# Gate-block stores to DRAM: which engine issues them, and their place in the dense-U loop

A Trainium2 kernel in raw Bass, reviewed for correctness before it was run.

## The reference

~~~python
import jax, jax.numpy as jnp
from jax import lax
import numpy as np
D_MODEL = 1024
BATCH = 1
SEQ = 512
DEPTH = 1
DEC_BATCH = 8
DEC_SEQ = 8
PAST_LEN = 1024
PAGE_SIZE = 128
MIX_DIM = D_MODEL
ATTN_DIM = MIX_DIM // 2
CONV_CH = MIX_DIM - ATTN_DIM
HEAD_DIM = 64
N_HEADS = ATTN_DIM // HEAD_DIM
N_KV_HEADS = 2
GQA_GROUP = N_HEADS // N_KV_HEADS
KV_DIM = N_KV_HEADS * HEAD_DIM
WINDOW = 128
ATTN_BLOCK = WINDOW
CONV_WIDTH = 31
IN_DIM = ATTN_DIM + 2 * KV_DIM + 2 * CONV_CH
SPLITS = [ATTN_DIM, ATTN_DIM + KV_DIM, ATTN_DIM + 2 * KV_DIM, ATTN_DIM + 2 * KV_DIM + CONV_CH]
PEER_HEADS = 8
N_KEYS = 128
N_EXPERTS = N_KEYS * N_KEYS
PEER_TOPK = 16
PEER_QDIM = 256
PEER_HALF = PEER_QDIM // 2
PEER_CHUNK = 128
EPS = 1e-6
NEG = -1e30
kernel_name = "hymba_swa_sink_conformer_peer_step"
def rms_norm(x, g):
    xf = x.astype(jnp.float32)
    y = xf * lax.rsqrt(jnp.mean(xf * xf, axis=-1, keepdims=True) + EPS)
    return (y * g.astype(jnp.float32)).astype(x.dtype)
def layer_norm(x, g, b):
    xf = x.astype(jnp.float32)
    mu = jnp.mean(xf, axis=-1, keepdims=True)
    var = jnp.mean(jnp.square(xf - mu), axis=-1, keepdims=True)
    y = (xf - mu) * lax.rsqrt(var + EPS)
    return (y * g.astype(jnp.float32) + b.astype(jnp.float32)).astype(x.dtype)
def _project(xn, w_in, q_g, k_g):
    lead = xn.shape[:-1]
    z = xn @ w_in
    q, k, v, val, gate = jnp.split(z, SPLITS, axis=-1)
    q = rms_norm(q.reshape(*lead, N_KV_HEADS, GQA_GROUP, HEAD_DIM), q_g)
    k = rms_norm(k.reshape(*lead, N_KV_HEADS, HEAD_DIM), k_g)
    v = v.reshape(*lead, N_KV_HEADS, HEAD_DIM)
    glu = val * jax.nn.sigmoid(gate)
    return q, k, v, glu
def _sink_attend(q, k, v, mask, sinks):
    s = jnp.einsum('...qkgd,...skd->...kgqs', q, k).astype(jnp.float32) * (HEAD_DIM ** -0.5)
    s = jnp.where(mask, s, NEG)
    sink = sinks.astype(jnp.float32).reshape(N_KV_HEADS, GQA_GROUP, 1, 1)
    m = jnp.maximum(jnp.max(s, axis=-1, keepdims=True), sink)
    p = jnp.exp(s - m)
    p = p / (jnp.sum(p, axis=-1, keepdims=True) + jnp.exp(sink - m))
    return jnp.einsum('...kgqs,...skd->...qkgd', p.astype(v.dtype), v)
def _attn_prompt(q, k, v, sinks):
    B, T = q.shape[0], q.shape[1]
    nb = T // ATTN_BLOCK
    qb = q.reshape(B, nb, ATTN_BLOCK, N_KV_HEADS, GQA_GROUP, HEAD_DIM)
    kb = k.reshape(B, nb, ATTN_BLOCK, N_KV_HEADS, HEAD_DIM)
    vb = v.reshape(B, nb, ATTN_BLOCK, N_KV_HEADS, HEAD_DIM)
    prev = lambda t: jnp.concatenate([jnp.zeros_like(t[:, :1]), t[:, :-1]], axis=1)
    kk = jnp.concatenate([prev(kb), kb], axis=2)
    vv = jnp.concatenate([prev(vb), vb], axis=2)
    start = jnp.arange(nb)[:, None, None] * ATTN_BLOCK
    qpos = start + jnp.arange(ATTN_BLOCK)[None, :, None]
    kpos = start + jnp.arange(2 * ATTN_BLOCK)[None, None, :] - ATTN_BLOCK
    mask = (kpos <= qpos) & (kpos > qpos - WINDOW) & (kpos >= 0)
    o = _sink_attend(qb, kk, vv, mask[:, None, None], sinks)
    return o.reshape(B, T, ATTN_DIM)
def _attn_sample(q, k, v, ck, cv, sinks):
    Bd, S = q.shape[0], q.shape[1]
    wb = ck.shape[1]
    kk = jnp.concatenate([ck, k], axis=1)
    vv = jnp.concatenate([cv, v], axis=1)
    qpos = PAST_LEN + jnp.arange(S)[:, None]
    kpos = PAST_LEN - wb + jnp.arange(wb + S)[None, :]
    mask = (kpos <= qpos) & (kpos > qpos - WINDOW)
    o = _sink_attend(q, kk, vv, mask, sinks)
    return o.reshape(Bd, S, ATTN_DIM), kk[:, -wb:], vv[:, -wb:]
def _conv_module(u_padded, w, b, ln_g, ln_b, pw):
    c = lax.conv_general_dilated(u_padded, w[:, None, :], window_strides=(1,), padding='VALID',
                                 dimension_numbers=('NWC', 'WIO', 'NWC'),
                                 feature_group_count=CONV_CH) + b
    return jax.nn.silu(layer_norm(c, ln_g, ln_b)) @ pw
def _merge(a, c, ga, gc, w_out):
    return jnp.concatenate([rms_norm(a, ga), rms_norm(c, gc)], axis=-1) @ w_out
def _peer(xn, wq, keys, u, v):
    lead = xn.shape[:-1]
    xt = xn.reshape(-1, D_MODEL)
    T = xt.shape[0]
    q = (xt @ wq).reshape(T, PEER_HEADS, 2, PEER_HALF).astype(jnp.float32)
    s = jnp.einsum('thpd,hpnd->thpn', q, keys.astype(jnp.float32))
    ts, ti = lax.top_k(s, PEER_TOPK)
    cand_s = (ts[:, :, 0, :, None] + ts[:, :, 1, None, :]).reshape(T, PEER_HEADS, PEER_TOPK * PEER_TOPK)
    cand_i = (ti[:, :, 0, :, None] * N_KEYS + ti[:, :, 1, None, :]).reshape(T, PEER_HEADS, PEER_TOPK * PEER_TOPK)
    best_s, pos = lax.top_k(cand_s, PEER_TOPK)
    idx = jnp.take_along_axis(cand_i, pos, axis=-1)
    gate = jax.nn.softmax(best_s, axis=-1).astype(xn.dtype)
    n_chunks = -(-T // PEER_CHUNK)
    pad = n_chunks * PEER_CHUNK - T
    xc = jnp.pad(xt, ((0, pad), (0, 0))).reshape(n_chunks, PEER_CHUNK, D_MODEL)
    ic = jnp.pad(idx, ((0, pad), (0, 0), (0, 0))).reshape(n_chunks, PEER_CHUNK, PEER_HEADS, PEER_TOPK)
    gc = jnp.pad(gate, ((0, pad), (0, 0), (0, 0))).reshape(n_chunks, PEER_CHUNK, PEER_HEADS, PEER_TOPK)
    def block(args):
        xb, ib, gb = args
        hu = jnp.einsum('chkd,cd->chk', jnp.take(u, ib, axis=0), xb)
        act = jax.nn.gelu(hu, approximate=False) * gb
        return jnp.einsum('chk,chkd->cd', act, jnp.take(v, ib, axis=0))
    out = lax.map(block, (xc, ic, gc)).reshape(-1, D_MODEL)[:T]
    return out.reshape(*lead, D_MODEL)
def setup_inputs(seed: int = 0) -> dict:
    key = jax.random.key(seed)
    ks = jax.random.split(key, 24)
    f32 = jnp.float32
    wbuf = min(WINDOW, PAST_LEN)
    nrm = lambda k, shape, scale: jax.random.normal(k, shape, f32) * scale
    gain = lambda k, shape: 1.0 + 0.02 * jax.random.normal(k, shape, f32)
    return {
        'x_prompt': nrm(ks[0], (BATCH, SEQ, D_MODEL), 1.0),
        'x_sample': nrm(ks[1], (DEC_BATCH, DEC_SEQ, D_MODEL), 1.0),
        'cache_k': nrm(ks[2], (DEPTH, DEC_BATCH, wbuf, N_KV_HEADS, HEAD_DIM), 1.0),
        'cache_v': nrm(ks[3], (DEPTH, DEC_BATCH, wbuf, N_KV_HEADS, HEAD_DIM), 1.0),
        'state_conv': nrm(ks[4], (DEPTH, DEC_BATCH, CONV_WIDTH - 1, CONV_CH), 0.5),
        'norm1_g': gain(ks[5], (DEPTH, D_MODEL)),
        'w_in': nrm(ks[6], (DEPTH, D_MODEL, IN_DIM), D_MODEL ** -0.5),
        'q_norm_g': gain(ks[7], (DEPTH, HEAD_DIM)),
        'k_norm_g': gain(ks[8], (DEPTH, HEAD_DIM)),
        'attn_sinks': nrm(ks[9], (DEPTH, N_HEADS), 0.5),
        'conv_w': nrm(ks[10], (DEPTH, CONV_WIDTH, CONV_CH), CONV_WIDTH ** -0.5),
        'conv_b': nrm(ks[11], (DEPTH, CONV_CH), 0.02),
        'conv_ln_g': gain(ks[12], (DEPTH, CONV_CH)),
        'conv_ln_b': nrm(ks[13], (DEPTH, CONV_CH), 0.02),
        'conv_pw_w': nrm(ks[14], (DEPTH, CONV_CH, CONV_CH), CONV_CH ** -0.5),
        'attn_out_g': gain(ks[15], (DEPTH, ATTN_DIM)),
        'conv_out_g': gain(ks[16], (DEPTH, CONV_CH)),
        'w_out': nrm(ks[17], (DEPTH, MIX_DIM, D_MODEL), MIX_DIM ** -0.5),
        'norm2_g': gain(ks[18], (DEPTH, D_MODEL)),
        'peer_wq': nrm(ks[19], (DEPTH, D_MODEL, PEER_HEADS * PEER_QDIM), D_MODEL ** -0.5),
        'peer_keys': nrm(ks[20], (DEPTH, PEER_HEADS, 2, N_KEYS, PEER_HALF), PEER_HALF ** -0.5),
        'peer_u': nrm(ks[21], (DEPTH, N_EXPERTS, D_MODEL), D_MODEL ** -0.5),
        'peer_v': nrm(ks[22], (DEPTH, N_EXPERTS, D_MODEL), 0.5),
    }
def reference(x_prompt, x_sample, cache_k, cache_v, state_conv, norm1_g, w_in, q_norm_g, k_norm_g,
              attn_sinks, conv_w, conv_b, conv_ln_g, conv_ln_b, conv_pw_w, attn_out_g, conv_out_g,
              w_out, norm2_g, peer_wq, peer_keys, peer_u, peer_v):
    xp, xs = x_prompt, x_sample
    pk, pv, pc, sk, sv, sc = [], [], [], [], [], []
    for l in range(DEPTH):
        xn = rms_norm(xp, norm1_g[l])
        q, k, v, glu = _project(xn, w_in[l], q_norm_g[l], k_norm_g[l])
        a = _attn_prompt(q, k, v, attn_sinks[l])
        zpad = jnp.zeros((xp.shape[0], CONV_WIDTH - 1, CONV_CH), glu.dtype)
        c = _conv_module(jnp.concatenate([zpad, glu], axis=1), conv_w[l], conv_b[l],
                         conv_ln_g[l], conv_ln_b[l], conv_pw_w[l])
        h = xp + _merge(a, c, attn_out_g[l], conv_out_g[l], w_out[l])
        xp = h + _peer(rms_norm(h, norm2_g[l]), peer_wq[l], peer_keys[l], peer_u[l], peer_v[l])
        pk.append(k[:, -WINDOW:])
        pv.append(v[:, -WINDOW:])
        pc.append(glu[:, -(CONV_WIDTH - 1):])
        xn = rms_norm(xs, norm1_g[l])
        q, k, v, glu = _project(xn, w_in[l], q_norm_g[l], k_norm_g[l])
        a, nk, nv = _attn_sample(q, k, v, cache_k[l], cache_v[l], attn_sinks[l])
        u_full = jnp.concatenate([state_conv[l], glu], axis=1)
        c = _conv_module(u_full, conv_w[l], conv_b[l], conv_ln_g[l], conv_ln_b[l], conv_pw_w[l])
        h = xs + _merge(a, c, attn_out_g[l], conv_out_g[l], w_out[l])
        xs = h + _peer(rms_norm(h, norm2_g[l]), peer_wq[l], peer_keys[l], peer_u[l], peer_v[l])
        sk.append(nk)
        sv.append(nv)
        sc.append(u_full[:, -(CONV_WIDTH - 1):])
    return (xp, xs, jnp.stack(pk), jnp.stack(pv), jnp.stack(pc), jnp.stack(sk), jnp.stack(sv), jnp.stack(sc))
_drawn_inputs = setup_inputs
def setup_inputs(seed=0):
    import zlib
    import numpy as np
    out = dict(_drawn_inputs(seed))
    spreads = {}
    factors = {'k_norm_g': 2.861, 'attn_sinks': 3.561, 'conv_ln_b': 2.704}
    for name, (base, spread) in spreads.items():
        noise = np.random.default_rng([zlib.crc32(name.encode()), seed]).standard_normal(out[name].shape)
        drawn = base * np.exp(spread * noise) if base else spread * noise
        out[name] = __import__('jax').numpy.asarray(drawn.astype(out[name].dtype))
    for name, factor in factors.items():
        out[name] = (out[name] * factor).astype(out[name].dtype)
    return out
~~~

## The kernel before

This version passed the check below.

Parts that the change does not touch are left out, as marked.

~~~python
import math
from contextlib import ExitStack
import concourse.bass as bass
from concourse import mybir
ALU = mybir.AluOpType
ACT = mybir.ActivationFunctionType
F32 = mybir.dt.float32
F32R = mybir.dt.float32r
I32 = mybir.dt.int32
U32 = mybir.dt.uint32
BF16 = mybir.dt.bfloat16
AX_X = mybir.AxisListType.X
P = 128
D = 1024
DC = D // P
SEQ = 512
NDB, DS = 8, 8
NS = NDB * DS
T = SEQ + NS
HD = 64
NKV, GQ = 2, 4
NH = NKV * GQ
CC = 4
TAPS = 31
PAD = TAPS - 1
WIN = 128
NEG = -1e30
LOW = -3e38
EPS = 1e-6
PH = 8
NM = 2 * PH
NKEY = 128
TOPK = 16
NPICK = PH * TOPK
NEXP = NKEY * NKEY
RING = 4
HALF = T // 2
DT = 384
GT = T - DT
DTI = DT // P
TA, TB = 3, 4
SLOTS = 7
RAWS = 3
TBLK = 24
NBLK = DT // TBLK
BATCH = 6
ABUF = 3
NBAT = DT // BATCH
JG = 16
NG = NKEY // JG
EP = 4
GL_TILES = (0, 1, 3, 4, 6, 7, 9, 10)
CUTS = ((0, 2, 16), (2, 4, 8), (4, 8, 4), (8, 16, 2))
NCAND = sum((b - a) * n for a, b, n in CUTS)
NROW = 3 * NPICK
UROW = NROW // 2
U_TOP = 17
U_PICK = 15
U_GATE = U_TOP + U_PICK * DTI
U_TAIL = NKEY - 2
U_FIRST = 2
def u_at(b):
    return U_GATE + U_FIRST + b * (U_TAIL - U_GATE - U_FIRST) // NBAT
ROWS_PICK = 21
ROWS_TB = 6
# ... lines 66 to 69 left out
V_ROWS_END = NKEY - 4
def v_rows(n):
    return V_ROW0 + min(n, V_ROWS_END) * (NROW - V_ROW0) // V_ROWS_END
RANKED = (TA, TB, 0, 1, 2)
ROWS_AFTER = {2: TA, 4: TB}
EXP_AFTER = {7: TA, 15: TB} | {U_TOP + U_PICK * _t + 9: _t for _t in range(DTI)}
KEYS_AFTER = {1: TA, 9: TB} | {U_TOP + U_PICK * _t: _t for _t in range(DTI)}
GELU_AFTER = {44: 0}
GELU_IN_V = {13: 1}
A_ORDER = [_m for _i in range(PH) for _m in (_i, _i + PH)]
# ... lines 80 to 82 left out
COLS = {}
# ... lines 84 to 88 left out
NCOL = _at
BLOCKS = ["K", "Q0", "Q1", "Q2", "Q3", "V"]
for _c in range(CC):
    BLOCKS += [f"val{_c}", f"gate{_c}"]
ROW_WO = len(BLOCKS) + 2
# ... lines 94 to 110 left out
CONV_AT = [0, 1, 2, 3, 5, 6, 8]
TAPS_AT = [0, 4, 8, 12, 16, 20, 24, 28, TAPS]
TILES = [(0, 128), (128, 128), (256, 128), (384, 128), (512, 64)]
# ... lines 114 to 139 left out
def hymba_peer(nc, xT_d, wblk_d, cols_d, maskp_d, masks_d, ident_d, ckT_d, cv_d, state_d, keysT_d, u_d, v_d, uT_d,
               gm_d, y_d, pk_d, pv_d, pc_d, sk_d, sv_d, sc_d):
    use = {}
    held = {}
# ... lines 144 to 153 left out
    with ExitStack() as ctx:
        def sb(name, shape, dt=F32):
            return ctx.enter_context(nc.sbuf_tensor(name, shape, dt))[:]
        def sem(name):
            return ctx.enter_context(nc.semaphore(name))
        ps = [ctx.enter_context(nc.psum_tensor(f"ps{i}", [P, 1024], F32)) for i in range(4)]
        hT = sb("hT", [P, DC, T])
        with ExitStack() as gemms:
            def eb(name, shape, dt=F32):
                return gemms.enter_context(nc.sbuf_tensor(name, shape, dt))[:]
# ... lines 164 to 167 left out
        with ExitStack() as gates:
            def gb(name, shape, dt=F32):
                return gates.enter_context(nc.sbuf_tensor(name, shape, dt))[:]
            kT3 = gb("kT3", [P, 3, DT])
            A = gb("gA", [P, ABUF, BATCH, NKEY])
            B = gb("gB", [P, ABUF, BATCH, NKEY])
            Gs = gb("Gs", [P, 2, NKEY, TBLK])
        with ExitStack() as picking:
            picking.enter_context(nc.sbuf_tensor("until_gates", [P, 9 * D], F32))
            hi_third = picking.enter_context(nc.sbuf_tensor("hi_third", [P, D], F32R))[:]
        Gl = sb("Gl", [P, 2, NBLK, JG, TBLK])
        cols = sb("cols_sb", [P, NCOL])
        ident = sb("ident_sb", [P, P])
# ... lines 181 to 183 left out
        with ExitStack() as mixer:
            def mb(name, shape, dt=F32):
                return mixer.enter_context(nc.sbuf_tensor(name, shape, dt))[:]
            mg = mb("mg", [P, DC, T])
            AT = mb("AT", [P, CC, DT])
# ... lines 189 to 202 left out
        with ExitStack() as last_loop:
            gel = last_loop.enter_context(nc.sbuf_tensor("gel", [P, EP, 2 * DT], F32))[:]
# ... lines 205 to 207 left out
        with ExitStack() as late:
            def lb(name, shape, dt=F32):
                return late.enter_context(nc.sbuf_tensor(name, shape, dt))[:]
# ... lines 211 to 231 left out
        with ExitStack() as ranking:
            keyx = ranking.enter_context(nc.sbuf_tensor("keyx", [P, 2 * PH * TOPK * TOPK], BF16))[:]
        acc = sb("acc", [P, 2, D])
        ring = sb("ring", [P, SLOTS, D])
        with ExitStack() as routing:
            def rb(name, shape, dt=F32):
                return routing.enter_context(nc.sbuf_tensor(name, shape, dt))[:]
            with ExitStack() as sums:
                cand = sums.enter_context(nc.sbuf_tensor("cand", [P, PH * NCAND], F32))[:]
# ... lines 241 to 252 left out
        ge_d = nc.dram_tensor("gelu_matrix", (NKEY // 2, P, 2 * DT), F32, kind="Internal").ap()
# ... lines 254 to 268 left out
        R = [sem(f"psum_ready{i}") for i in range(8)]
        F = [sem(f"psum_free{i}") for i in range(8)]
# ... lines 271 to 303 left out
        s_craw = sem("conv_raw_ready")
        s_sqcr = sem("sq_conv_raw_ready")
        s_mg = sem("merged_ready")
        s_h = sem("h_ready")
        s_sqh = sem("sqh_ready")
        s_xn2 = sem("xn2_ready")
        s_top = sem("topk_ready")
        s_l1 = sem("keys_ranked")
        s_mv = sem("tileB_moved")
        s_up = sem("tileB_upper_ready")
        s_xh = sem("xh_ready")
        s_xl = sem("xl_ready")
        s_kf = sem("keys_as_floats")
        s_kx = sem("keys_expanded")
        s_kt3 = sem("picksT_ready")
        g_in = [sem(f"row_landed{i}") for i in range(SLOTS)]
        g_used = sem("row_used")
        s_hu2 = sem("hu_done")
        s_gel = sem("gelu_rows_ready")
        s_ab = sem("onehots_ready")
        s_ag = sem("gates_applied")
        s_gmm = sem("gate_batch_built")
        s_gev = sem("gate_batch_copied")
        s_gst = sem("gate_block_stored")
        r_in = [sem(f"raw_landed{i}") for i in range(RAWS)]
        s_hi = sem("hi_ready")
        s_lo = sem("lo_ready")
        s_hud = sem("hu_dense_ready")
        s_ge = sem("gelu_dense_ready")
        s_ges = [sem(f"gelu_stored{i}") for i in range(2)]
        e_in = [sem(f"gelu_landed{i}") for i in range(EP)]
        s_gl = [sem(f"gates_landed{i}") for i in range(2)]
        s_mu = sem("act_dense_ready")
        s_ah = sem("ah_ready")
        s_al = sem("al_ready")
        s_vd = sem("v_tile_used")
        s_yd = sem("y_dense_copied")
        s_hr = sem("residual_transposed")
        s_hk = sem("residual_kept")
        s_ad = sem("act_chain")
        s_dd = sem("dve_chain")
        s_pd = sem("pool_chain")
        s_sum = sem("chunks_summed")
        s_y = sem("acc_done")
        s_out = sem("y_stored")
        s_o2 = sem("small_outputs_stored")
        def mid(ap):
            return ap.rearrange("p (b s) -> p b s", b=NDB)
        block = ctx.enter_context(nc.Block())
        @block.sync
        def _(sp):
            def small_outputs():
                sp.wait_ge(s_qk, 5)
                sp.wait_ge(s_v, 2)
                sp.wait_ge(s_glu, 2 * CC)
                sp.wait_ge(s_cache, 48)
                sp.dma_start(pk_d, kT[:, SEQ - WIN:SEQ]).then_inc(s_o2, 16)
                sp.dma_start(pv_d, vtok[:, 3, :]).then_inc(s_o2, 16)
                sp.dma_start(pc_d, gpad[:, :, SEQ:SEQ + PAD]).then_inc(s_o2, 16)
                sp.dma_start(sk_d[:, :, 0:WIN - DS], ckT[:, :, DS:WIN]).then_inc(s_o2, 16)
                sp.dma_start(sk_d[:, :, WIN - DS:WIN], mid(kT[:, SEQ:T])).then_inc(s_o2, 16)
                sp.dma_start(sv_d[0:WIN - DS, :, :], cv[DS:WIN, :, :]).then_inc(s_o2, 16)
                for b in range(NDB):
                    sp.dma_start(sv_d[WIN - DS:WIN, b, :], vtok[b * DS:(b + 1) * DS, 4, :]).then_inc(s_o2, 16)
                sp.dma_start(sc_d, spad[:, :, :, DS:DS + PAD]).then_inc(s_o2, 16)
            def load_block(n):
                if n >= RING:
                    pair, done = use[block_use(n - RING)]
                    sp.wait_ge(R[pair], done)
                if BLOCKS[n][:3] in ("woa", "wob"):
                    cut = (D // 2) * (BLOCKS[n][2] == "b")
                    sp.dma_start(wring[:, n % RING, 0:D // 2],
                                 wblk_d[block_row(n)][:, cut:cut + D // 2]).then_inc(w_in[n % RING], 16)
                else:
                    sp.dma_start(wring[:, n % RING, :], wblk_d[block_row(n)]).then_inc(w_in[n % RING], 16)
            def load_raw(s):
                src = uT_d[s] if s < NKEY else v_d[(s - NKEY) * P:(s - NKEY + 1) * P, :]
                sp.dma_start(raw[:, s % RAWS, :], src).then_inc(r_in[s % RAWS], 16)
            def store_gelu(k):
                sp.wait_ge(s_ge, 2 * k + 2)
                sp.dma_start(ge_d[k], gest[:, k % 2, :]).then_inc(s_ges[k % 2], 16)
            def after_u(n):
                sp.wait_ge(s_lo, n + 1)
                load_raw(n + RAWS)
                if n % 2 == 1 and n >= 3:
                    store_gelu((n - 3) // 2)
            def load_gelu(k):
                sp.wait_ge(s_ges[k % 2], 16 * (k // 2 + 1))
                sp.dma_start(gel[:, k % EP, :], ge_d[k]).then_inc(e_in[k % EP], 16)
            def load_gates(g, b):
                sp.dma_start(Gl[:, g % 2, b:b + 2].rearrange("p b j t -> p b (j t)"),
                             gm_d[b:b + 2, :, g * JG:(g + 1) * JG, :].rearrange("b p j t -> p b (j t)")
                             ).then_inc(s_gl[g % 2], 16)
            sp.dma_start(cols[:, :], cols_d).then_inc(s_cl, 16)
            for c in range(DC):
                sp.dma_start(hT[:, c, :], xT_d[:, c, :]).then_inc(x_in[c], 16)
            for n in range(len(BLOCKS)):
                if n == 1:
                    sp.dma_start(maskp[:, :], maskp_d).then_inc(s_ct, 16)
                    sp.dma_start(masks[:, :, :], masks_d).then_inc(s_ct, 16)
                    sp.dma_start(ident[:, :], ident_d).then_inc(s_ct, 16)
                if n == 3:
                    sp.dma_start(spad[:, :, :, 0:PAD], state_d).then_inc(s_stpad, 16)
                    sp.dma_start(ckT[:, :, :], ckT_d).then_inc(s_cache, 16)
                    sp.dma_start(cv[:, :, :], cv_d).then_inc(s_cache, 16)
                    sp.dma_start(keysT[:, :, :], keysT_d).then_inc(s_cache, 16)
                if BLOCKS[n] == "pw0":
                    small_outputs()
                if BLOCKS[n] == "wo4":
                    sp.wait_ge(s_o2, 16 * 15)
                    for r in range(RAWS):
                        load_raw(r)
                load_block(n)
            for n in range(U_TOP):
                after_u(n)
            for n in range(U_TOP, U_GATE + U_FIRST):
                after_u(n)
            for b in range(NBAT):
                for n in range(u_at(b), u_at(b + 1)):
                    after_u(n)
                if b % (TBLK // BATCH) == TBLK // BATCH - 1:
                    i = b // (TBLK // BATCH)
                    sp.wait_ge(s_gev, b + 1)
                    sp.dma_start(gm_d[i].rearrange("p j t -> p (j t)"),
                                 Gs[:, i % 2].rearrange("p j t -> p (j t)")).then_inc(s_gst, 16)
            for n in range(U_TAIL, NKEY):
                after_u(n)
                if n == NKEY - 2:
                    sp.wait_ge(s_gst, 16 * NBLK)
                    load_gelu(0)
                    for b in range(0, NBLK, 2):
                        load_gates(0, b)
                    for k in range(1, EP):
                        load_gelu(k)
            store_gelu(NKEY // 2 - 1)
            for n in range(NKEY):
                sp.wait_ge(s_mu, n + 1)
                if n % 2 == 1 and n // 2 + EP < NKEY // 2:
                    load_gelu(n // 2 + EP)
                if n % JG in GL_TILES and n // JG + 1 < NG:
                    load_gates(n // JG + 1, 2 * GL_TILES.index(n % JG))
                if n + RAWS < NKEY:
                    sp.wait_ge(s_lo, NKEY + n + 1)
                    load_raw(NKEY + n + RAWS)
            sp.wait_ge(s_y, 1)
            sp.dma_start(y_d[DT:SEQ, :], acc[:, 0, :]).then_inc(s_out, 16)
            sp.wait_ge(s_up, 1)
            sp.dma_start(xtok[0:NS, 0, :], acc[NS:P, 1, :]).then_inc(s_mv, 16)
            sp.wait_ge(s_y, 2)
            sp.dma_start(y_d[SEQ:T, :], acc[0:NS, 1, :]).then_inc(s_out, 16)
            for t in range(DTI):
                sp.wait_ge(s_yd, t + 1)
                sp.dma_start(y_d[t * P:(t + 1) * P, :], ring[:, t, :]).then_inc(s_out, 16)
            sp.wait_ge(s_out, 16 * (2 + DTI))
            sp.wait_ge(s_o2, 16 * 15)
        @block.tensor
        def _(pe):
            nblk = [0]
            def take(name):
                for earlier in after[name]:
                    bank, n = use[earlier]
                    pe.wait_ge(F[bank], n)
                return region(name), R[use[name][0]]
            def gemm(name, rhs, kc=DC, cut=0, last=True, made=None, base=0):
                out, ready = take(name)
                n = nblk[0]
                if cut == 0:
                    pe.wait_ge(w_in[n % RING], 16 * (n // RING + 1))
                for k in range(kc):
                    if made is not None:
                        pe.wait_ge(made, base + k + 1)
                    w = wring[:, n % RING, (cut + k) * P:(cut + k + 1) * P]
                    for a in range(2):
                        mm = nc.tensor.matmul(out[:, a * 512:a * 512 + HALF], w, rhs[:, k, a * HALF:(a + 1) * HALF],
                                              start=(k == 0), stop=(k == kc - 1))
                mm.then_inc(ready, 1)
                if last:
                    nblk[0] += 1
            def group_gemm(name, src, kc, cut=0, last=True, made=None, base=0):
                out, ready = take(name)
                n = nblk[0]
                if cut == 0:
                    pe.wait_ge(w_in[n % RING], 16 * (n // RING + 1))
                for k in range(kc):
                    if made is not None:
                        pe.wait_ge(made, base + k + 1)
                    rhs = src(k)
                    mm = nc.tensor.matmul(out[:, 0:rhs.shape[1]], wring[:, n % RING, (cut + k) * P:(cut + k + 1) * P],
                                          rhs, start=(k == 0), stop=(k == kc - 1))
                mm.then_inc(ready, 1)
                if last:
                    nblk[0] += 1
            def means(name, ones, src, n, made):
                out, ready = take(name)
                for k in range(n):
                    pe.wait_ge(made, k + 1)
                    for a in range(2):
                        mm = nc.tensor.matmul(out[:, a * 512:a * 512 + HALF], ones[:, :],
                                              src(k)[:, a * HALF:(a + 1) * HALF], start=(k == 0), stop=(k == n - 1))
                mm.then_inc(ready, 1)
            def group_means(name, src, n, made=None, base=0):
                out, ready = take(name)
                for k in range(n):
                    if made is not None:
                        pe.wait_ge(made, base + k + 1)
                    rhs = src(k)
                    mm = nc.tensor.matmul(out[:, 0:rhs.shape[1]], on512[:, :], rhs, start=(k == 0), stop=(k == n - 1))
                mm.then_inc(ready, 1)
            pe.wait_ge(s_ones, 5)
            means("ms1", on1024, lambda k: mg[:, k, :], DC, s_sq1)
            def norm_qk(i):
                pe.wait_ge(s_sqk, i + 1)
                means(["Kn", "Q0n", "Q1n", "Q2n", "Q3n"][i], onblk, lambda k: sq[:, i % 2, :], 1, s_sqk)
            out, ready = take("K")
            pe.wait_ge(w_in[0], 16)
            for k in range(DC):
                pe.wait_ge(s_xg, k + 1)
                w = wring[:, 0, k * P:(k + 1) * P]
                for a in range(2):
                    mm = nc.tensor.matmul(out[:, a * 512:a * 512 + HALF], w, xn[:, k, a * HALF:(a + 1) * HALF],
                                          start=(k == 0), stop=(k == DC - 1))
                mm.then_inc(s_kc if k < DC - 1 else ready, 1)
            nblk[0] += 1
            gemm("Q0", xn, made=s_xn)
            norm_qk(0)
            for j in range(1, 4):
                gemm(f"Q{j}", xn)
                norm_qk(j)
            out, ready = take("V")
            n = nblk[0]
            pe.wait_ge(w_in[n % RING], 16 * (n // RING + 1))
            for t, (t0, w) in enumerate(TILES):
                for k in range(DC):
                    mm = nc.tensor.matmul(out[0:w, t * P:(t + 1) * P], xn[:, k, t0:t0 + w],
                                          wring[:, n % RING, k * P:(k + 1) * P], start=(k == 0), stop=(k == DC - 1))
            mm.then_inc(ready, 1)
            nblk[0] += 1
            norm_qk(4)
            def conv_taps(i):
                c = CC - 1
                if i == 0:
                    take("taps")
                    pe.wait_ge(s_glu, 2 * c + 2)
                    pe.wait_ge(s_tap, TAPS)
                    pe.wait_ge(s_stpad, 16)
# ... lines 549 to 797 left out
            for b in range(NBAT):
                pe.wait_ge(s_ab, 2 * b + 2)
                pe.wait_ge(s_ag, b + 1)
                if b >= ABUF:
                    pe.wait_ge(s_gev, b - ABUF + 1)
                for t in range(BATCH):
                    c = (t // 3) * 512 + (t % 3) * NKEY
                    mm = nc.tensor.matmul(ps[b % ABUF][:, c:c + NKEY], A[:, b % ABUF, t, :], B[:, b % ABUF, t, :],
                                          start=True, stop=True)
                mm.then_inc(s_gmm, 1)
                for n in range(u_at(b), u_at(b + 1)):
                    dense_u(n)
            pe.wait_ge(s_gev, NBAT)
            for t in range(DTI):
                for c in range(DC):
# ... lines 813 to 831 left out
        def _(act):
# ... lines 833 to 971 left out
                nc.scalar.activation(first(keyx, "l k", l=n, k=TOPK),
                                     keyf[:, 0:n].unsqueeze(2).broadcast_to([P, n, TOPK]), ACT.Copy).then_inc(s_kx, 1)
            def gate_exp(t):
                act.wait_ge(s_top, 2 * RANKED.index(t) + 1)
                g = ijg[:, t, 2, 0:heads(t) * TOPK]
                nc.scalar.activation(g, g, ACT.Exp).then_inc(s_ex, 1)
            def step(n):
                act.wait_ge(s_hud, n + 1)
                k = n // 2
                if k >= 2 and n % 2 == 0:
                    act.wait_ge(s_ges[k % 2], 16 * (k // 2))
                nc.scalar.activation(gest[:, k % 2, (n % 2) * DT:(n % 2 + 1) * DT],
                                     ps[3][:, (n % 2) * 512:(n % 2) * 512 + DT], ACT.Gelu).then_inc(s_ge, 1)
                if n + 3 < U_GATE:
                    high(n + 3)
                elif n + 2 >= U_GATE:
                    high(n + 2)
                if n in EXP_AFTER:
                    gate_exp(EXP_AFTER[n])
                if n in KEYS_AFTER:
                    expand_keys(KEYS_AFTER[n])
            def gelu_rows(t):
                act.wait_ge(s_hu2, t + 1)
                v = hu[:, t, 0:NPICK // (t + 1)]
                nc.scalar.activation(v, v, ACT.Gelu).then_inc(s_gel, 1)
            def sample_transposed():
                p = ready("PTS")
                bank, n = use["O7"]
                act.wait_ge(R[bank], n)
                link(nc.scalar.activation(PTb[:, 0:512], p[:, 0:512], ACT.Copy))
                nc.scalar.activation(PTb[0:NS, 512:1024], p[0:NS, 512:1024], ACT.Copy).then_inc(s_pt, 1)
                act.wait_ge(s_pt, 9)
                act.sem_inc(F[use["PTS"][0]], 1)
            def block_b(m):
                query_out(f"wqb{m}", m, 0, DT, f"scb{m - 2}" if m >= 2 else None)
                if m:
                    score_out(m - 1)
            unit_exps(6)
            block_b(0)
            block_b(1)
            unit_transposed(6)
            block_b(2)
            unit_exps(7)
            block_b(3)
            unit_transposed(7)
            exps(8, 4, lambda j: Pb[:, j * 192:(j + 1) * 192], None, 0)
            block_b(4)
            squares(lambda c: mgb[:, CC + c, :], lambda c: caccb[:, c, :], s_dm, CC, s_sqc)
            block_b(5)
            sample_transposed()
            block_b(6)
            root("varb", rsb[:, 1, :], GT)
            swish(lambda c: caccb[:, c, :], CC)
            act.wait_ge(s_at, 9)
            for c in range(CC):
                nc.scalar.activation(mgb[:, c, :], ATb[:, c, :], ACT.Square).then_inc(s_sqa, 1)
            block_b(7)
            block_b(8)
            root("msAb", rsb[:, 0, :], GT)
            act.wait_ge(s_mg, DC + CC)
            pointwise_out("pwb", lambda c: ATb[:, c, :], lambda c: mgb[:, CC + c, :], GT, CC)
            block_b(9)
            root("msCb", rsb[:, 1, :], GT)
            block_b(10)
            h_squares(0, DC, DC, DT, GT)
            block_b(11)
            act.wait_ge(s_mg, DC + 2 * CC)
            root("ms2b", rsb[:, 0, :], GT)
            for m in range(12, NM):
                block_b(m)
            for k, m in enumerate(A_ORDER):
                query_out(f"wqa{m}", k, DT, GT, f"sca{A_ORDER[k - 2]}" if k >= 2 else None)
                if k:
                    score_out_a(k - 1)
                else:
                    score_out(NM - 1)
                if k in (NM - 8, NM - 6):
                    high((k - (NM - 8)) // 2)
            score_out_a(NM - 1)
            high(2)
            for n in range(U_TOP):
                step(n)
                if n in ROWS_AFTER:
                    token_rows(f"xt{ROWS_AFTER[n]}", ROWS_AFTER[n], xtok, P // TILES[ROWS_AFTER[n]][1])
            for n in range(U_TOP, U_GATE):
                step(n)
            for t in range(DTI):
                p = ready(f"tr{t}")
                nc.scalar.activation(kT3[:, :, t * P:(t + 1) * P], p[:, 0:3 * P].rearrange("p (a b) -> p a b", a=3),
                                     ACT.Copy).then_inc(s_kt3, 1)
                act.wait_ge(s_kt3, t + 1)
                act.sem_inc(F[use[f"tr{t}"][0]], 1)
            for t in (TA, TB):
                token_rows(f"ht{t}", t, acc)
            def apply_gates(b):
                act.wait_ge(s_ab, 2 * b + 1)
                for t in range(BATCH):
                    tok = b * BATCH + t
                    ins = nc.scalar.activation(A[:, b % ABUF, t, :], A[:, b % ABUF, t, :], ACT.Copy,
                                               scale=kT3[:, 2, tok:tok + 1])
                ins.then_inc(s_ag, 1)
            step(U_GATE)
            apply_gates(0)
            step(U_GATE + 1)
            for b in range(NBAT):
                i = b // (TBLK // BATCH)
                o = b % (TBLK // BATCH) * BATCH
                if b + 1 < NBAT:
                    apply_gates(b + 1)
                act.wait_ge(s_gmm, b + 1)
                if o == 0 and i >= 2:
                    act.wait_ge(s_gst, 16 * (i - 1))
                dst = Gs[:, i % 2, :, o:o + BATCH].rearrange("p j (a t) -> p a t j", a=2)
                src = ps[b % ABUF][:, :].rearrange("p (a c) -> p a c", a=2)[:, :, 0:3 * NKEY].rearrange(
                    "p a (t j) -> p a t j", t=3)
                nc.scalar.activation(dst, src, ACT.Copy).then_inc(s_gev, 1)
                if b in GELU_AFTER:
                    gelu_rows(GELU_AFTER[b])
                for n in range(u_at(b), u_at(b + 1)):
                    step(n)
            for t in range(DTI):
                act.wait_ge(s_hr, t + 1)
                nc.scalar.activation(hT[:, :, t * P:(t + 1) * P], ps[t][:, :].rearrange("p (c d) -> p c d", c=DC),
                                     ACT.Copy).then_inc(s_hk, 1)
            for n in range(U_TAIL, NKEY):
                step(n)
            for n in range(NKEY):
                if n >= 2:
                    act.wait_ge(s_vd, n - 1)
                    high(NKEY + n)
                if n in GELU_IN_V:
                    gelu_rows(GELU_IN_V[n])
                act.wait_ge(s_mu, n + 1)
                nc.scalar.activation(ah[:, n % 2, :], mt[:, n % 2, :], ACT.Copy).then_inc(s_ah, 1)
        @block.gpsimd
        def _(pool):
            chain = [0]
            def link(ins):
                chain[0] += 1
                ins.then_inc(s_pd, 1)
                pool.wait_ge(s_pd, chain[0])
            link(nc.gpsimd.memset(onblk[:, :], 0.0))
            for n, (part, value) in enumerate(((on1024[:, :], 1.0 / D), (on512[:, :], 1.0 / (CC * P)),
                                               (onblk[0:HD, 0:HD], 1.0 / HD), (onblk[HD:P, HD:P], 1.0 / HD),
                                               (epst[:, :], EPS))):
                nc.gpsimd.memset(part, value).then_inc(s_ones, 1)
                pool.wait_ge(s_ones, n + 1)
            nc.gpsimd.memset(gpad[:, :, 0:PAD], 0.0).then_inc(s_pz, 1)
            def chunk_sum(dst, src, n, made, base=0):
                pool.wait_ge(made, base + 2)
                add = nc.gpsimd.tensor_tensor(dst, src(0), src(1), ALU.add)
                for k in range(2, n):
                    link(add)
                    pool.wait_ge(made, base + k + 1)
                    add = nc.gpsimd.tensor_tensor(dst, dst, src(k), ALU.add)
                add.then_inc(s_sum, 1)
            chunk_sum(rsb[:, 0, :], lambda k: caccb[:, (k - 1) % CC, :], CC, s_conv_b)
            chunk_sum(mgb[:, CC, :], lambda k: mgb[:, CC + k, :], CC, s_sqc, CC)
            chunk_sum(mgb[:, 0, :], lambda k: mgb[:, k, :], CC, s_sqa, CC)
            chunk_sum(mgb[:, CC, :], lambda k: mgb[:, CC + k, :], CC, s_sqcr, CC)
            chunk_sum(xn[:, 0, DT:T], lambda k: xn[:, k, DT:T], DC, s_sqh, DC)
            pool.wait_ge(s_o2, 16 * 15)
            pool.wait_ge(s_top, 2)
            for r in range(NROW):
                t, c, table = row_of(r, u_d, v_d)
                if r == NPICK:
                    pool.wait_ge(s_top, 4)
                if r >= SLOTS:
                    pool.wait_ge(g_used, r - SLOTS + 1)
                pool.indirect_dma_start(ring[:, r % SLOTS, :], None, table,
                                        bass.IndirectOffsetOnAxis(idx[:, t, c:c + 1], 0)).then_inc(g_in[r % SLOTS], 16)
        @block.vector
        def _(dve):
            chain = [0]
            def link(ins):
                chain[0] += 1
                ins.then_inc(s_dd, 1)
                dve.wait_ge(s_dd, chain[0])
            def ready(name):
                bank, n = use[name]
                dve.wait_ge(R[bank], n)
                return region(name)
            nrt = [0]
            def rstd(name, dst):
                nrt[0] += 1
                dve.wait_ge(s_rt, nrt[0])
                bank, n = use[name]
                nc.vector.reciprocal(dst, dst).then_inc(F[bank], 1)
                dve.wait_ge(F[bank], n)
            dve.wait_ge(s_cl, 16)
            for c in range(DC):
                dve.wait_ge(x_in[c], 16)
                nc.vector.tensor_scalar(xn[:, c, :], hT[:, c, :], col("g1", c), None, ALU.mult).then_inc(s_xg, 1)
            rstd("ms1", rs[:, 0, :])
            for c in range(DC):
                if c < DC - 1:
                    dve.wait_ge(s_kc, c + 1)
                else:
                    dve.wait_ge(R[use["K"][0]], use["K"][1])
                nc.vector.tensor_tensor(xn[:, c, :], xn[:, c, :], rs[:, 0, :], ALU.mult).then_inc(s_xn, 1)
            p = ready("K")
            nc.vector.tensor_tensor(two(p), two(p), two(rs[:, 0, :]), ALU.mult).then_inc(s_kr, 1)
            dve.wait_ge(s_kr, 1)
            dve.wait_ge(s_xn, DC)
            for i, (name, nm) in enumerate([("K", "Kn"), ("Q0", "Q0n"), ("Q1", "Q1n"), ("Q2", "Q2n"), ("Q3", "Q3n")]):
                rstd(nm, rs[:, 0, :])
                dst = kT if i == 0 else qT[:, i - 1, :]
                nc.vector.scalar_tensor_tensor(out=two(dst), in0=two(region(name)),
                                               scalar=col("kg") if i == 0 else col("qg"), in1=two(rs[:, 0, :]),
                                               op0=ALU.mult, op1=ALU.mult).then_inc(s_qk, 1)
                dve.wait_ge(s_qk, i + 1)
                dve.sem_inc(F[use[name][0]], 1)
            def softmax_max(u, S, n, sink):
                link(nc.vector.tensor_reduce(st[:, 0, 0:n], S, AX_X, ALU.max))
                link(nc.vector.tensor_tensor(st[:, 0, 0:n], st[:, 0, 0:n], sink, ALU.max))
                link(nc.vector.tensor_tensor(st[:, 3, 0:n], sink, st[:, 0, 0:n], ALU.subtract))
                nc.vector.tensor_scalar(st[:, 1, 0:n], st[:, 0, 0:n], -1.0, None, ALU.mult).then_inc(s_nm, 1)
            def softmax_div(u, S, n, w):
                dve.wait_ge(s_ex, u + 1)
                link(nc.vector.tensor_tensor(st[:, 4, 0:n], st[:, 2, 0:n], st[:, 3, 0:n], ALU.add))
                link(nc.vector.reciprocal(st[:, 5, 0:n], st[:, 4, 0:n]))
                nc.vector.tensor_tensor(S, S, st[:, 5, 0:n].unsqueeze(2).broadcast_to([P, n, w]),
                                        ALU.mult).then_inc(s_p, 1)
            tap_cuts = [0, 8, 16, 24, TAPS]
            def conv_a(i):
                c = i // 4
                if i % 4 == 0:
                    dve.wait_ge(s_pz, 1)
                    dve.wait_ge(s_glu, 2 * c + 2)
                for j in range(tap_cuts[i % 4], tap_cuts[i % 4 + 1]):
                    w = col("cw", c * TAPS + j)
                    if j == 0:
                        ins = nc.vector.tensor_scalar(cacc[:, c, :], gpad[:, c, j:j + DT], w, col("cb", c), ALU.mult, ALU.add)
                    else:
                        ins = nc.vector.scalar_tensor_tensor(out=cacc[:, c, :], in0=gpad[:, c, j:j + DT], scalar=w,
                                                             in1=cacc[:, c, :], op0=ALU.mult, op1=ALU.add)
                    if j < TAPS - 1:
                        link(ins)
                    else:
                        ins.then_inc(s_conv_a, 1)
            def conv_b(i):
# ... lines 1213 to 1228 left out
            def unit_max(u):
                k0 = 0 if u // 2 else WIN
                p = ready(f"S{u}")
                S = Pb.rearrange("p (j k) -> p j k", j=GQ)[:, :, k0:]
# ... lines 1233 to 1388 left out
            def picks(t, lows, rows=()):
                n = RANKED.index(t)
                H = heads(t)
# ... lines 1392 to 1513 left out
            S = Pb[:, 0:768].rearrange("p (j k) -> p j k", j=4)
# ... lines 1515 to 1575 left out
            def onehots(b):
                if b >= ABUF:
                    dve.wait_ge(s_gmm, b - ABUF + 1)
                tok = b * BATCH
                for dst, half in ((A, 0), (B, 1)):
                    nc.vector.tensor_tensor(dst[:, b % ABUF], iota.unsqueeze(1).broadcast_to([P, BATCH, NKEY]),
                                            kT3[:, half, tok:tok + BATCH].unsqueeze(2).broadcast_to([P, BATCH, NKEY]),
                                            ALU.is_equal).then_inc(s_ab, 1)
            onehots(0)
# ... lines 1585 to 1627 left out
_OUTS = [("y", (T, D)), ("pk", (P, WIN)), ("pv", (WIN, P)), ("pc", (P, CC, PAD)), ("sk", (P, NDB, WIN)),
         ("sv", (WIN, NDB, P)), ("sc", (P, CC, NDB, PAD))]
def kernel(**inputs):
# ... lines 1631 to 1651 left out
    cols = [vec(i["norm1_g"]), vec(i["norm2_g"]), vec(i["attn_out_g"][0][feat.reshape(-1)]), vec(i["conv_out_g"]),
            np.tile(i["q_norm_g"][0], 2)[:, None], np.tile(i["k_norm_g"][0], 2)[:, None], vec(i["conv_b"]),
# ... lines 1654 to 1676 left out
    args = [nc.dram_tensor(f"in_{k}", a.shape, mybir.dt.from_np(a.dtype), kind="ExternalInput").ap()
            for k, a in arrays.items()]
    args.append(nc.dram_tensor("gate_matrix", (NBLK, P, NKEY, TBLK), F32, kind="Internal").ap())
    args += [nc.dram_tensor(f"out_{k}", s, F32, kind="ExternalOutput").ap() for k, s in _OUTS]
# ... lines 1681 to 1689 left out
~~~

## The change

The gate matrix is built in batches of six tokens, gathered in the double-buffered `Gs`, and written to `gm_d` one 24-token block at a time. This version issues those stores from the ScalarE queue, directly behind the copies that fill `Gs`, instead of from the sync queue. The sync engine then no longer waits on `s_gev` between raw-row loads, so the U stream can run ahead. Each store follows the batch's `step` calls, so the wait on the copy should already be met.

~~~diff
--- before.py
+++ after.py
@@ -420,13 +420,8 @@
                 after_u(n)
             for b in range(NBAT):
                 for n in range(u_at(b), u_at(b + 1)):
                     after_u(n)
-                if b % (TBLK // BATCH) == TBLK // BATCH - 1:
-                    i = b // (TBLK // BATCH)
-                    sp.wait_ge(s_gev, b + 1)
-                    sp.dma_start(gm_d[i].rearrange("p j t -> p (j t)"),
-                                 Gs[:, i % 2].rearrange("p j t -> p (j t)")).then_inc(s_gst, 16)
             for n in range(U_TAIL, NKEY):
                 after_u(n)
                 if n == NKEY - 2:
                     sp.wait_ge(s_gst, 16 * NBLK)
@@ -1088,8 +1083,12 @@
                 if b in GELU_AFTER:
                     gelu_rows(GELU_AFTER[b])
                 for n in range(u_at(b), u_at(b + 1)):
                     step(n)
+                if o == TBLK - BATCH:
+                    act.wait_ge(s_gev, b + 1)
+                    act.dma_start(gm_d[i].rearrange("p j t -> p (j t)"),
+                                  Gs[:, i % 2].rearrange("p j t -> p (j t)")).then_inc(s_gst, 16)
             for t in range(DTI):
                 act.wait_ge(s_hr, t + 1)
                 nc.scalar.activation(hT[:, :, t * P:(t + 1) * P], ps[t][:, :].rearrange("p (c d) -> p c d", c=DC),
                                      ACT.Copy).then_inc(s_hk, 1)
~~~

## The check

The check is the build for the chip, then a run in the instruction-level simulator with its race detector on. The run must end, and the outputs must be finite and agree with the reference within bounds. The ways it can end:

A. it passes
B. a data race: two accesses to the same memory (SBUF, PSUM or DRAM) that nothing orders, a PSUM bank conflict among them
C. a semaphore race: a wait that different increments can meet, or an increment or clear that is not ordered with a wait and can change what the wait sees
D. deadlock or hang: instructions wait on each other for ever, whether the build finds the cycle, the simulator stops, or the run times out
E. NaN or inf turns up in an output or on the way
F. wrong values: finite, but they differ from the reference by more than the check allows
G. a read of memory that was never written or still holds another tile's data, or an access out of bounds
H. the build refuses the kernel: no space, an operand or instruction that the hardware rules do not allow, or a check of the builder such as low-precision accumulation
I. the chip stops the program with an error

## The review, before the run

**Trip counts.** `NBAT` = 384/6 = 64 and `NBLK` = 384/24 = 16. In the ACT loop `o = b % 4 * 6`, so `o == TBLK - BATCH` means 18, that is b = 3, 7, …, 63. That gives sixteen stores with i = 0..15, the same set as before. `i` and `o` are recomputed each trip, and `step`, `apply_gates` and `gelu_rows` have their own scopes.

**Copy into Gs, then store.** Four activations write `Gs[:, i % 2]` and each increments `s_gev` once. `act.wait_ge(s_gev, b + 1)` covers all four before the DMA issues. Program order alone would not be enough; this wait closes it.

**Gs reuse.** Block i overwrites the half that store i-2 read. `if o == 0 and i >= 2: act.wait_ge(s_gst, 16 * (i - 1))` asks for i-1 stores. At i = 2 that is 16, store 0. The guard is unchanged and sits ahead of the first copy.

**Shared semaphore s_gst (least trusted).** At that wait store i-1 has been issued too, so two stores can be counting on one semaphore. The Trainium skill's DMA page warns that partial increments of a later transfer can fill an earlier one's count. In the old code SP issued store i-1 once `s_gev` reached 4i, which precedes ACT's wait in block i. Both versions put all sixteen stores on one queue and never wait on `s_gst` for store i-2 before issuing i-1. That pattern passed, and the move does not widen it. A block also spans about four dense-U steps against one 1.5 MiB transfer.

**gm_d written, then read.** `load_gates` runs on SP after `sp.wait_ge(s_gst, 16 * NBLK)` = 256, the full count. Writes from the ACT queue and reads from the SP queue are therefore ordered.

**Gl over the gates area.** `Gl` is allocated after the `gates` stack closes. It takes 48 KiB against about 46.5 KiB for `kT3`, `A`, `B` and `Gs`, so it very likely shares their bytes. SP used to wait on `s_gev` 64 directly. Now the order runs through the last store: ACT waited for `s_gev` 64, whose copy waited for `s_gmm` 64, which follows `s_ab` and `s_ag`. All readers of `A`, `B` and `kT3` have finished, and count 256 shows that all `Gs` reads are done.

**Lost SP waits.** `load_raw` is still guarded by `s_lo` and `store_gelu` by `s_ge`. The first U steps already ran without an `s_gev` wait, so neither relied on one.

**Deadlock.** ACT's new wait is on its own earlier increment. The last store follows step 125, which needs raw row 125, loaded by `after_u(122)`. Step 124 needs gelu store 60, issued in `after_u(123)`. SP stops for `s_gst` only at n = 126, after `after_u(126)` has issued row 129. No cycle exists, and SP has strictly fewer waits than before.

**Build rules.** ScalarE can issue hardware-generated DMAs. The store has no cast, transpose or accumulate, both sides are F32 with 128 partitions, and there is no PSUM operand. No semaphore or buffer is added.

**End of run.** SP still waits for all sixteen stores before loading gates, so none is left in flight.

**Numerics and layout.** Source and destination views are the same as before, so the values cannot change.

Chances: A 0.89, B 0.03, C 0.04, D 0.01, E 0.003, F 0.01, G 0.004, H 0.01, I 0.003.

Forecast: A

## The result

The version failed with a semaphore race.

~~~text
SemaphoreRace: Activation (I-10247) waits for semaphore $188 gate_block_stored >= 16, which can be met by Activation (I-10181) (incremented it to 16) and also by Activation (I-10237) (incremented it to 32): on hardware the wait may pass after either.
~~~

## The repair

A later version passed the same check. Against the failing version:

~~~diff
--- before.py
+++ after.py
@@ -318,19 +318,19 @@
         s_kt3 = sem("picksT_ready")
         g_in = [sem(f"row_landed{i}") for i in range(SLOTS)]
         g_used = sem("row_used")
         s_hu2 = sem("hu_done")
         s_gel = sem("gelu_rows_ready")
         s_ab = sem("onehots_ready")
         s_ag = sem("gates_applied")
         s_gmm = sem("gate_batch_built")
         s_gev = sem("gate_batch_copied")
-        s_gst = sem("gate_block_stored")
+        s_gst = [sem(f"gate_block_stored{i}") for i in range(2)]
         r_in = [sem(f"raw_landed{i}") for i in range(RAWS)]
         s_hi = sem("hi_ready")
         s_lo = sem("lo_ready")
         s_hud = sem("hu_dense_ready")
         s_ge = sem("gelu_dense_ready")
         s_ges = [sem(f"gelu_stored{i}") for i in range(2)]
         e_in = [sem(f"gelu_landed{i}") for i in range(EP)]
         s_gl = [sem(f"gates_landed{i}") for i in range(2)]
         s_mu = sem("act_dense_ready")
@@ -418,19 +418,20 @@
                 after_u(n)
             for n in range(U_TOP, U_GATE + U_FIRST):
                 after_u(n)
             for b in range(NBAT):
                 for n in range(u_at(b), u_at(b + 1)):
                     after_u(n)
             for n in range(U_TAIL, NKEY):
                 after_u(n)
                 if n == NKEY - 2:
-                    sp.wait_ge(s_gst, 16 * NBLK)
+                    for half in s_gst:
+                        sp.wait_ge(half, 16 * (NBLK // 2))
                     load_gelu(0)
                     for b in range(0, NBLK, 2):
                         load_gates(0, b)
                     for k in range(1, EP):
                         load_gelu(k)
             store_gelu(NKEY // 2 - 1)
             for n in range(NKEY):
                 sp.wait_ge(s_mu, n + 1)
                 if n % 2 == 1 and n // 2 + EP < NKEY // 2:
@@ -1069,31 +1070,31 @@
             apply_gates(0)
             step(U_GATE + 1)
             for b in range(NBAT):
                 i = b // (TBLK // BATCH)
                 o = b % (TBLK // BATCH) * BATCH
                 if b + 1 < NBAT:
                     apply_gates(b + 1)
                 act.wait_ge(s_gmm, b + 1)
                 if o == 0 and i >= 2:
-                    act.wait_ge(s_gst, 16 * (i - 1))
+                    act.wait_ge(s_gst[i % 2], 16 * (i // 2))
                 dst = Gs[:, i % 2, :, o:o + BATCH].rearrange("p j (a t) -> p a t j", a=2)
                 src = ps[b % ABUF][:, :].rearrange("p (a c) -> p a c", a=2)[:, :, 0:3 * NKEY].rearrange(
                     "p a (t j) -> p a t j", t=3)
                 nc.scalar.activation(dst, src, ACT.Copy).then_inc(s_gev, 1)
                 if b in GELU_AFTER:
                     gelu_rows(GELU_AFTER[b])
                 for n in range(u_at(b), u_at(b + 1)):
                     step(n)
                 if o == TBLK - BATCH:
                     act.wait_ge(s_gev, b + 1)
                     act.dma_start(gm_d[i].rearrange("p j t -> p (j t)"),
-                                  Gs[:, i % 2].rearrange("p j t -> p (j t)")).then_inc(s_gst, 16)
+                                  Gs[:, i % 2].rearrange("p j t -> p (j t)")).then_inc(s_gst[i % 2], 16)
             for t in range(DTI):
                 act.wait_ge(s_hr, t + 1)
                 nc.scalar.activation(hT[:, :, t * P:(t + 1) * P], ps[t][:, :].rearrange("p (c d) -> p c d", c=DC),
                                      ACT.Copy).then_inc(s_hk, 1)
             for n in range(U_TAIL, NKEY):
                 step(n)
             for n in range(NKEY):
                 if n >= 2:
                     act.wait_ge(s_vd, n - 1)
~~~

## Why

**The fault.** All sixteen gate-block stores count on one semaphore, `s_gst`. ACT waits on it for the second-newest store when the newest has already been issued. After the change, ACT issues each store at the end of a trip with `o == TBLK - BATCH`:

`Gs[:, i % 2].rearrange("p j t -> p (j t)")).then_inc(s_gst, 16)`

It guards the reuse of a `Gs` half with:

`act.wait_ge(s_gst, 16 * (i - 1))`

**The arithmetic.** `TBLK // BATCH` is 4, so stores fall at b = 3, 7, 11 and so on. The guard runs at b = 8, 12, 16 and so on, with i = 2, 3, 4.

A threshold of 16 occurs only at i = 2, so I-10247 is the wait at b = 8. In ACT's program order exactly two increments of `s_gst` stand before it. They are store 0 at b = 3, which is I-10181, and store 1 at b = 7, which is I-10237.

No wait on ACT between the two is on `s_gst`; the one placed directly before store 1 is `act.wait_ge(s_gev, b + 1)`. That wait covers the copies into `Gs` and says nothing about store 0's completion. Both stores can therefore be in flight at the wait.

The 16 of such a 128-partition store is a sum of single increments from engines that finish independently. Some of store 1's increments can make up for ones store 0 still owes. The value 16 then does not prove that store 0 has finished reading `Gs[:, 0]`, which the next copy overwrites. The same holds for each later i.

**The repair.** It makes one semaphore per half:

- The declaration becomes `s_gst = [sem(f"gate_block_stored{i}") for i in range(2)]`.
- The store increments `s_gst[i % 2]`.
- The guard becomes `act.wait_ge(s_gst[i % 2], 16 * (i // 2))`.

At i = 2 the guard asks `s_gst[0]` for 16, and only store 0 has been issued on it. In general, i // 2 stores of that parity precede the guard, and the threshold is their full sum. The next store on that semaphore is store i, which stands after the guard in the same queue. Nothing else can fill the count, so this is a cure and not a silencing.

The SP line becomes a loop that asks each half for `16 * (NBLK // 2)`, which is 128, or eight stores each. It follows from the split. The old final wait for 256 was already the sum of every store and was not ambiguous. No line of the repair is unrelated.

**Not settled.** The version before the change had the same counter and the same guard, with the stores issued by SP, and it passed. There, program order on ACT did not place store i-1 before ACT's wait. After the change it does. That is one visible difference, but the detector's rule is not shown, so why the older form passed stays open. Its pass does not show that the count was sound.

Another possible repair is to keep one semaphore and have ACT wait for `16 * i` before issuing store i (not run).

## On a chip

It could do harm: the Trainium skill's page on DMA says that increments of a later transfer can complete an earlier one's count on a shared semaphore, and reports stale data from this on trn2. Here the copies of block i could overwrite a `Gs` half that store i-2 is still reading, so wrong gates would reach `gm_d`. How often is not shown, since each store gets about four batches of time before its wait and no chip run is given.

## The review in hindsight

The review found the right place, called it "least trusted", and cited the rule about partial increments, yet gave C only 0.04 and chose A. The step that went wrong was "That pattern passed, and the move does not widen it." It took the earlier pass as proof for a new order of issue. It did not say that program order on ACT now puts store i-1 in front of the wait. Before, store i-1 sat on SP, with no program order against ACT's wait. Now it sits on ACT in front of that wait.

The support it added, "A block also spans about four dense-U steps against one 1.5 MiB transfer", is an estimate of time and orders nothing. Counting the increments issued before the guard at i = 2 gives 32 against a threshold of 16, with no wait on store 0 before store 1.

The kernel also shows the sound form nearby. `s_ges` is a pair indexed by `k % 2` with the threshold `16 * (k // 2)`, and `s_gl` is split the same way. A double buffer whose store count was not split stood out before any run.

## What to carry to other kernels

When a change moves a DMA to another queue, redo the count for every wait on its semaphore, even if the count and threshold are unchanged. For each wait, add up all increments that may already have been issued. If the sum exceeds the threshold and nothing forces the earlier transfer to finish before the later one is issued, the wait does not identify which transfer is done. Give each buffer slot its own semaphore, and check that each threshold then equals everything that can have been issued on it before the wait passes, unless something forces the earlier transfer to finish before the later one is issued. A pass of the earlier version, or plenty of time between transfers, does not replace that count.
